# A change to a kernel

A Trainium2 kernel in Tile. Each change is traced through the code before it is run; then its result is given, and at the end why.

## The inputs

From the reference program:

~~~python
D_MODEL = 1024
BATCH = 1
SEQ = 512
DEPTH = 2
CHUNK = 64
Q_BLOCK = 128
NORM_EPS = 1e-6
N_MIXERS = 2
N_GDN_LAYERS = (DEPTH + 1) // 2
N_MLA_LAYERS = DEPTH // 2
GDN_K_HEADS = D_MODEL // 128
GDN_V_HEADS = 2 * GDN_K_HEADS
GDN_HEAD_K = 128
GDN_HEAD_V = 128
GDN_CONV = 4
GDN_KEY_DIM = GDN_K_HEADS * GDN_HEAD_K
GDN_VAL_DIM = GDN_V_HEADS * GDN_HEAD_V
GDN_CONV_DIM = 2 * GDN_KEY_DIM + GDN_VAL_DIM
GDN_IN_DIM = GDN_CONV_DIM + GDN_VAL_DIM + 2 * GDN_V_HEADS
MLA_HEADS = D_MODEL // 128
MLA_Q_RANK = 3 * D_MODEL // 8
MLA_KV_RANK = D_MODEL // 4
MLA_NOPE = 128
MLA_ROPE = 64
MLA_V = 128
MLA_IN_DIM = MLA_Q_RANK + MLA_KV_RANK + MLA_ROPE
ROPE_BASE = 10000.0
D_FF = -(-8 * D_MODEL // (3 * 256)) * 256
kernel_name = "hybrid_gdn_mla_chunk_causal_trunk"
_drawn_inputs = setup_inputs
def setup_inputs(seed: int = 0) -> dict:
    key = jax.random.key(seed)
    ks = jax.random.split(key, 24)
    f32 = jnp.float32
    def dense(k, shape, fan_in):
        return jax.random.normal(k, shape, f32) * fan_in ** -0.5
    def gain(k, shape):
        return 1.0 + 0.02 * jax.random.normal(k, shape, f32)
    x = jax.random.normal(ks[0], (BATCH, SEQ, D_MODEL), f32)
    offsets = jax.random.randint(ks[1], (BATCH, 1), 0, 128) * CHUNK
    positions = (offsets + jnp.arange(SEQ, dtype=jnp.int32)[None, :]).astype(jnp.int32)
    dt = jnp.exp(jax.random.uniform(ks[7], (N_GDN_LAYERS, GDN_V_HEADS), f32,
                                    math.log(1e-3), math.log(1e-1)))
    return {
        "x": x,
        "positions": positions,
        "norm_mix": gain(ks[2], (DEPTH, D_MODEL)),
        "norm_ffn": gain(ks[3], (DEPTH, D_MODEL)),
        "gdn_w_in": dense(ks[4], (N_GDN_LAYERS, D_MODEL, GDN_IN_DIM), D_MODEL),
        "gdn_conv_w": dense(ks[5], (N_GDN_LAYERS, GDN_CONV, GDN_CONV_DIM), GDN_CONV),
        "gdn_a_log": jnp.log(jax.random.uniform(ks[6], (N_GDN_LAYERS, GDN_V_HEADS), f32, 1.0, 16.0)),
        "gdn_dt_bias": dt + jnp.log(-jnp.expm1(-dt)),
        "gdn_out_norm": gain(ks[8], (N_GDN_LAYERS, GDN_HEAD_V)),
        "gdn_w_out": dense(ks[9], (N_GDN_LAYERS, GDN_VAL_DIM, D_MODEL), GDN_VAL_DIM),
        "mla_w_in": dense(ks[10], (N_MLA_LAYERS, D_MODEL, MLA_IN_DIM), D_MODEL),
        "mla_q_norm": gain(ks[11], (N_MLA_LAYERS, MLA_Q_RANK)),
        "mla_w_q_up": dense(ks[12], (N_MLA_LAYERS, MLA_Q_RANK, MLA_HEADS * (MLA_NOPE + MLA_ROPE)), MLA_Q_RANK),
        "mla_kv_norm": gain(ks[13], (N_MLA_LAYERS, MLA_KV_RANK)),
        "mla_w_kv_up": dense(ks[14], (N_MLA_LAYERS, MLA_KV_RANK, MLA_HEADS * (MLA_NOPE + MLA_V)), MLA_KV_RANK),
        "mla_w_out": dense(ks[15], (N_MLA_LAYERS, MLA_HEADS * MLA_V, D_MODEL), MLA_HEADS * MLA_V),
        "ffn_w_gate_up": dense(ks[16], (DEPTH, D_MODEL, 2 * D_FF), D_MODEL),
        "ffn_w_down": dense(ks[17], (DEPTH, D_FF, D_MODEL), D_FF),
        "final_norm": gain(ks[18], (D_MODEL,)),
    }
def setup_inputs(seed=0):
    import zlib
    import numpy as np
    out = dict(_drawn_inputs(seed))
    spreads = {}
    factors = {'norm_ffn': 3.139,
     'gdn_out_norm': 4.427,
     'mla_q_norm': 8.0,
     'mla_kv_norm': 8.0,
     'final_norm': 2.906}
    for name, (base, spread) in spreads.items():
        noise = np.random.default_rng([zlib.crc32(name.encode()), seed]).standard_normal(out[name].shape)
        drawn = base * np.exp(spread * noise) if base else spread * noise
        out[name] = __import__('jax').numpy.asarray(drawn.astype(out[name].dtype))
    for name, factor in factors.items():
        out[name] = (out[name] * factor).astype(out[name].dtype)
    return out
~~~

## The kernel

This version passes the check below. Parts that the changes do not touch are left out, as marked.

~~~python
import math
from contextlib import ExitStack
import numpy as np
import concourse.bass as bass
import concourse.tile as tile
from concourse import mybir
from concourse.masks import make_identity
from concourse._compat import with_exitstack
F32 = mybir.dt.float32
F32R = mybir.dt.float32r
I32 = mybir.dt.int32
AF = mybir.ActivationFunctionType
ALU = mybir.AluOpType
AX = mybir.AxisListType
P = 128
T = 512
D = 1024
KT = D // P
WST = 3
WK = 4
FRONT = (0, 1) * 8
EARLY = 6
SPARE = (2.2, 4.2)
DOWN = ((0, 8), (8, 7), (15, 7))
EPS = 1e-6
DFF = 2816
FT = DFF // P
CH = 64
NCH = T // CH
KH = 8
VH = 16
QR = 3
KVR = 2
RD = 64
PI_LO = 3.1415925
SCALE = 192.0 ** -0.5
def _view(t, off, dims):
    return bass.AP(tensor=t.tensor, offset=t.offset + off, ap=[t.ap[0]] + dims)
@with_exitstack
def tile_trunk(ctx, tc, x, positions, norm_mix, norm_ffn, gdn_w_in, gdn_conv_w, gdn_a_log,
# ... lines 41 to 46 left out
    cp = ctx.enter_context(tc.tile_pool(name="cp", bufs=1))
    wp = ctx.enter_context(tc.tile_pool(name="wp", bufs=2))
    bp = ctx.enter_context(tc.tile_pool(name="bp", bufs=1))
    sp = ctx.enter_context(tc.tile_pool(name="sp", bufs=2))
    pp = ctx.enter_context(tc.tile_pool(name="pp", bufs=2, space=bass.MemoryType.PSUM))
    dp = ctx.enter_context(tc.tile_pool(name="dp", bufs=1, space=bass.MemoryType.DRAM))
    T2_BUFS = 7
    PS_BUFS = {"mm": 2, "sm": 2, "aa": 2, "st": 2}
    def psum(tag, shape=(P, T)):
        return pp.tile(list(shape), F32, name="ps_" + tag, tag=tag, bufs=PS_BUFS[tag])
    def temp(shape, dtype=F32):
        return sp.tile(list(shape), dtype, name="temp", tag="t2", bufs=T2_BUFS)
    def slot(shape, tag, dtype=F32):
        return bp.tile(list(shape), dtype, name="slot_" + tag, tag=tag)
    ident = cp.tile([P, P], F32, name="ident")
    make_identity(nc, ident)
    ones = cp.tile([P, P], F32, name="ones")
    dve.memset(ones, 1.0)
    neghalf = cp.tile([P, 8], F32, name="neghalf")
    dve.memset(neghalf, -0.5)
    x_rows = slot([P, 4, D], "z0")
    mix_rows, gain_rows, conv_rows = temp([16, P]), temp([30, P]), temp([P, P])
    for t in range(4):
        sync.dma_start(x_rows[:, t], x[0, t * P:(t + 1) * P, :])
        if t == 1:
            sync.dma_start(mix_rows, norm_mix.rearrange("l (r p) -> (l r) p", p=P))
    ba_w = temp([P, KT, 32])
    sync.dma_start(ba_w, gdn_w_in[0][:, 6144:6176].rearrange("(k p) c -> p k c", p=P))
    gains = cp.tile([P, 46], F32, name="gains")
    convw = cp.tile([P, 4, 32], F32, name="convw")
    hcol = cp.tile([64, 2], F32, name="hcol")
    ps = psum("aa")
    pe.transpose(ps[:, 0:16], mix_rows, ident[:16, :16])
    dve.tensor_copy(gains[:, 0:16], ps[:, 0:16])
    def load_tables():
        sync.dma_start(conv_rows, gdn_conv_w[0].rearrange("k (t p) -> (k t) p", p=P))
        sync.dma_start(hcol[32:48, 0:1], gdn_a_log[0].rearrange("(h o) -> h o", o=1))
        sync.dma_start(hcol[32:48, 1:2], gdn_dt_bias[0].rearrange("(h o) -> h o", o=1))
        sync.dma_start(gain_rows[0:16, :], norm_ffn.rearrange("l (r p) -> (l r) p", p=P))
        for r0, n, src in ((16, 8, final_norm), (24, 3, mla_q_norm[0]), (27, 2, mla_kv_norm[0]),
                           (29, 1, gdn_out_norm[0])):
            sync.dma_start(gain_rows[r0:r0 + n, :], src.rearrange("(r p) -> r p", p=P))
    def turn_tables():
        ps = psum("aa")
        pe.transpose(ps[:, 0:P], conv_rows, ident)
        dve.tensor_copy(convw, ps[:, 0:P].rearrange("p (k t) -> p k t", k=4))
        ps = psum("aa")
        pe.transpose(ps[:, 0:30], gain_rows, ident[:30, :30])
        dve.tensor_copy(gains[:, 16:46], ps[:, 0:30])
    def gain(row):
        return gains[:, row:row + 1]
    def split(hi, lo, src):
        act.activation(hi, src, AF.Copy)
        return dve.tensor_tensor(lo, src, hi.bitcast(F32), op=ALU.subtract)
    def after(first, then):
        tc.add_manual_dep(then.ins, first.ins.name, mybir.DependencyInfo(
            mybir.DependencyClass.NoSync, mybir.DependencyReason.DATA))
    order, loaded, parted, room, last_split = [], [], [], [], [None]
    def load_next():
        src, nk = order.pop(0)
        st = wp.tile([P, KT, P], F32, name="wst", tag="wst", bufs=WST)
        sync.dma_start(st[:, :nk], src.rearrange("(k p) c -> p k c", p=P))
        loaded.append((st, nk))
    def split_next():
        st, nk = loaded.pop(0)
        pair = ([], [])
        for k0 in range(0, nk, WK):
            n = min(WK, nk - k0)
            if room:
                hi, lo = room.pop(0)
            else:
                hi = wp.tile([P, WK, P], F32R, name="whi", tag="whi", bufs=2 * KT // WK)
                lo = wp.tile([P, WK, P], F32R, name="wlo", tag="wlo", bufs=2 * KT // WK)
            last_split[0] = split(hi[:, :n], lo[:, :n], st[:, k0:k0 + n])
            for part, t in zip(pair, (hi, lo)):
                part.extend(t[:, i] for i in range(n))
        parted.append(pair)
    def weights():
        while order and len(loaded) + len(parted) < 3:
            load_next()
        while loaded and len(parted) < 2:
            split_next()
        return parted.pop(0)
    def columns(src, tiles):
        return [(src[:, t * P:(t + 1) * P], KT) for t in tiles]
    def ffn_units(layer):
        wg, wd = ffn_w_gate_up[layer], ffn_w_down[layer]
        return (columns(wg, [t for m in range(FT) for t in (m, FT + m)])
                + [(wd[k0 * P:(k0 + nk) * P, m * P:(m + 1) * P], nk)
                   for m in range(KT) for k0, nk in DOWN])
    def mm3(o, ah, al, bh, bl, start, stop):
        pe.matmul(o, lhsT=ah, rhs=bh, start=start, stop=False)
        pe.matmul(o, lhsT=ah, rhs=bl, start=False, stop=False)
        return pe.matmul(o, lhsT=al, rhs=bh, start=False, stop=stop)
    def dense(o, w, nk, rh, rl, k0=0, start=True, stop=True):
        for k in range(nk):
            last = mm3(o, w[0][k], w[1][k], rh[k0 + k], rl[k0 + k],
                       start and k == 0, stop and k == nk - 1)
        return last
    def rstd(ssq, n, scale):
        ms = sp.tile([P, 4], F32, name="ms", tag="ms")
        r = sp.tile([P, 4], F32, name="r", tag="rs", bufs=3)
        dve.tensor_scalar(ms[:, :n], ssq, scale, EPS, op0=ALU.mult, op1=ALU.add)
        pool.tensor_tensor(r[:, :n], ms[:, :n], neghalf[:, :n], op=ALU.pow)
        return r
    def token_sum(acc):
        ps = psum("aa")
        for t in range(4):
            pe.matmul(ps[:, t:t + 1], lhsT=acc[:, t * P:(t + 1) * P], rhs=ones[:, 0:1],
                      start=True, stop=True)
        return ps[:, 0:4]
    def spread(r):
        diag = temp([P, 4, P])
        dve.tensor_tensor(diag, ident.unsqueeze(1).broadcast_to([P, 4, P]),
                          r.unsqueeze(2).broadcast_to([P, 4, P]), op=ALU.mult)
        ps = psum("aa")
        pe.matmul(ps, lhsT=ones, rhs=diag.rearrange("p a b -> p (a b)"), start=True, stop=True)
        rb = sp.tile([P, T], F32, name="rb", tag="rb", bufs=2)
        act.activation(rb, ps, AF.Copy)
        return rb
    def add_square(acc, src, first):
        if first:
            act.activation(acc, src, AF.Square)
        else:
            sq = temp([P, T])
            act.activation(sq, src, AF.Square)
            dve.tensor_tensor(acc, acc, sq, op=ALU.add)
    def new_acc():
        return sp.tile([P, T], F32, name="acc", tag="acc", bufs=1)
    def new_h():
        pair = (bp.tile([P, KT, T], F32R, name="h_hi", tag="h_hi"),
                bp.tile([P, KT, T], F32R, name="h_lo", tag="h_lo"))
        return tuple([t[:, k] for k in range(KT)] for t in pair)
    def gained(h, kt, src, row):
        act.activation(h[0][kt], src, AF.Copy, scale=gain(row))
        return dve.scalar_tensor_tensor(h[1][kt], src, gain(row), h[0][kt].bitcast(F32),
                                        op0=ALU.mult, op1=ALU.subtract)
    h = new_h()
    banks = [psum(tag) for tag in ("mm", "sm", "st", "aa") for _ in range(2)]
    ssq = sp.tile([P, 2, 4], F32, name="ssq", tag="ssq")
# ... lines 187 to 208 left out
        last = gained(h, k, banks[k], k)
    gdn = ExitStack()
    gp = gdn.enter_context(tc.tile_pool(name="gp", bufs=2, reuse_waits="tile"))
    w_in = gdn_w_in[0]
    GH = KH // 2
    qks = [slot([P, GH, NCH, 2, CH], "q%d" % g) for g in range(2)]
    qkh = [qks[kh // GH][:, kh % GH] for kh in range(KH)]
    turn, last_mm = [0], [None]
    def project(tags=("mm", "mm")):
        turn[0] += 1
        ps = psum(tags[turn[0] % len(tags)])
        w = weights()
        last_mm[0] = dense(ps, w, KT, h[0], h[1])
        return ps
    def conv(ct, dst, tags=("mm", "st")):
        ps = project(tags)
        y = temp([P, T])
        act.activation(y, ps, AF.Copy, scale=convw[:, 3, ct:ct + 1])
        for s in (1, 2, 3):
            dve.scalar_tensor_tensor(y[:, s:], ps[:, :T - s], convw[:, 3 - s, ct:ct + 1],
                                     y[:, s:], op0=ALU.mult, op1=ALU.add)
        act.activation(dst, y.rearrange("p (c t) -> p c t", c=NCH), AF.Silu)
        return last_mm[0]
# ... lines 232 to 246 left out
    ps = psum("mm")
    dense(ps, [[t[:, k] for k in range(KT)] for t in (bah, bal)], KT, h[0], h[1])
    turn_tables()
    gb_d = dp.tile([2, VH, T], F32, name="gb_d")
    row = temp([64, T])
# ... lines 252 to 264 left out
    def vec(name):
        return gp.tile([P, CH], F32, name=name, tag=name, bufs=1)
# ... lines 267 to 270 left out
    eG, kd = vec("eG"), vec("kd")
    act.activation(eG, G, AF.Exp)
    act.activation(kd, G, AF.Exp, scale=-1.0, bias=G[:, CH - 1:CH])
    dec = bp.tile([P, 3, 32, 32], F32, name="dec", tag="s12")
    H = CH // 2
    def g_i(t):
        return _view(t, 0, [[H, 2], [0, H], [1, H]])
    def g_j(t):
        return _view(t, 0, [[H, 2], [1, H], [0, H]])
# ... lines 280 to 285 left out
    qsum = gp.tile([P, KH, NCH], F32, name="qsum", tag="qsum", bufs=1)
    kk_d = dp.tile([KH, NCH, CH, CH], F32, name="kk_d")
    qk_d = dp.tile([KH, NCH, CH, CH], F32, name="qk_d")
    def gather(dst, src, kh):
        pool.dma_start(dst[kh * 16:(kh + 1) * 16, :],
                       bass.AP(tensor=src.tensor, offset=src.offset,
                               ap=[[0, 2], [CH * CH, NCH], [1, CH * CH]]))
    def gram_k(kh):
        ps = psum("sm")
        for c in range(NCH):
            k = qkh[kh][:, c, 0]
            rows, cols = slice(c % 2 * CH, (c % 2 + 1) * CH), slice(c // 2 * CH, (c // 2 + 1) * CH)
            pe.matmul(ps[rows, cols], lhsT=k, rhs=k, start=True, stop=True)
        sg = temp([P, NCH // 2, CH])
        act.activation(sg, ps[:, 0:4 * CH].rearrange("p (c i) -> p c i", i=CH), AF.Copy)
        pool.dma_start(kk_d[kh].rearrange("(a b) j i -> (b j) a i", b=2), sg)
        gather(gm, kk_d[kh], kh)
    def gram_q(kh):
        ps = psum("sm")
        for c in range(NCH):
            pe.matmul(ps[:, c * CH:(c + 1) * CH], lhsT=qkh[kh][:, c].rearrange("p a b -> p (a b)"),
                      rhs=qkh[kh][:, c, 1], start=True, stop=True)
        sg = temp([P, NCH, CH])
        rows = ps.rearrange("p (c i) -> p c i", i=CH)
        act.activation(sg[:CH], rows[:CH], AF.Copy)
        dve.tensor_tensor(sg[CH:], rows[CH:], ident[CH:, CH:].unsqueeze(1).broadcast_to([CH, NCH, CH]), op=ALU.mult)
        dve.tensor_reduce(qsum[CH:, kh], sg[CH:], op=ALU.add, axis=AX.X)
        pool.dma_start(qk_d[kh].rearrange("c j i -> j c i"), sg[:CH])
        gather(qm, qk_d[kh], kh)
    for kh in range(KH):
        projected = conv(8 + kh, qkh[kh][:, :, 0])
        if kh:
            with tc.issue_after(projected.ins):
                gram_k(kh - 1)
    def blocks(t):
        return (_view(t, 0, [[H * CH + H, 2], [CH, H], [1, H]]), _view(t, H, [[CH, H], [1, H]]))
    def project_v(g, dst, tags):
        for i in range(2 * GH):
            vt = 2 * GH * g + i
            yield conv(16 + vt, dst[:, i // 2, :, i % 2], tags)
    def project_z(g, dst, tags):
        for i in range(2 * GH):
            ps = project(tags)
            act.activation(dst[:, i], ps, AF.Silu)
            yield last_mm[0]
    vs, zs, og, ol = [None] * 2, [None] * 2, [None] * 2, [None] * 2
    def units():
        for kh in range(KH):
            conv(kh, qkh[kh][:, :, 1])
            with tc.issue_after(last_mm[0].ins):
                if kh:
                    gram_q(kh - 1)
                else:
                    gram_k(KH - 1)
            yield 0
        vs[0] = slot([P, GH, NCH, 2, CH], "v0")
        zs[0] = slot([P, 2 * GH, T], "z0")
        va, za = (f(0, t, ("mm", "st")) for f, t in ((project_v, vs[0]), (project_z, zs[0])))
        for i, kind in enumerate(FRONT):
            next(za if kind else va)
            if i == 0:
                with tc.issue_after(last_mm[0].ins):
                    gram_q(KH - 1)
            yield kind
        vs[1] = slot([P, GH, NCH, 2, CH], "v1")
        for _ in project_v(1, vs[1], ("mm", "st")):
            yield 0
    fill = units()
    def dense_tiles(n):
        for _ in range(n):
            next(fill)
    def scratch(shape, name):
        return dp.tile(list(shape), F32, name=name)
    u_d, t_d, pa_d, pb_d, pc_d = (scratch([P, H, H], n) for n in ("u_d", "t_d", "pa_d", "pb_d", "pc_d"))
    qm_d = scratch([P, CH, CH], "qm_d")
    pm = slot([P, 2, H, H], "s8")
    after(last, pool.memset(pm, 0.0))
    pool.memset(_view(pm, 0, [[H * H, 2], [H + 1, H]]), 1.0)
    dense_tiles(EARLY)
    d01, d2 = blocks(gm)
    b2, s1n, vbc = vec("b2"), vec("s1n"), vec("vbc")
    sums, rkq, nt = (gp.tile([P, 2, CH], F32, name=n, tag=n, bufs=1) for n in ("sums", "rkq", "nt"))
    rk = rkq[:, 0]
    def flip(v):
        two = gp.tile([P, 2, CH], F32, name="two", tag="two", bufs=1)
        dve.tensor_copy(two, v.unsqueeze(1).broadcast_to([P, 2, CH]))
        ps = psum("aa")
        with tc.issue_after(last_mm[0].ins):
            pe.transpose(ps[:, 0:P], two.rearrange("p a b -> p (a b)"), ident)
        return ps
    def stacked(ps, name):
        t = gp.tile([P, KH, NCH], F32, name=name, tag=name, bufs=1)
        pv = ps[:, 0:P].rearrange("p (k h c) -> p k h c", k=KH, h=2)
        for hh in range(2):
            dve.tensor_copy(t[hh * CH:(hh + 1) * CH], pv[hh * CH:(hh + 1) * CH, :, hh])
        return t
    def flat(ps, name):
        t = gp.tile([P, P], F32, name=name, tag=name, bufs=1)
        dve.tensor_copy(t, ps[:, 0:P])
        return t
    turned, scan_in = {}, {}
    def inverse():
        sk, lk = sums[:, 0], nt[:, 0]
        dve.tensor_scalar(sk, _view(gm, 0, [[CH + 1, CH]]), 1e-6, None, op0=ALU.add)
        dve.reciprocal(b2, sk)
        dve.tensor_tensor(b2, b2, beta, op=ALU.mult)
        dve.tensor_tensor(d01, d01, dec[:, 0:2], op=ALU.mult)
        yield 3.3
        dve.tensor_tensor(d01, d01, g_i(b2), op=ALU.mult)
        yield 2.3
        dve.tensor_tensor(d2, d2, dec[:, 2], op=ALU.mult)
        dve.tensor_tensor(d2, d2, b2[:, H:].unsqueeze(1).broadcast_to([P, H, H]), op=ALU.mult)
        pool.dma_start(u_d, d2)
        pool.affine_select(out=dec[:, 0:2], in_=dec[:, 0:2], compare_op=ALU.is_ge, fill=0.0, base=0,
                           pattern=[[0, 2], [-1, H], [1, H]], channel_multiplier=0)
        yield 2.4
        for j in range(H - 1):
            n, w = j + 1, H - 1 - j
            tv = temp([P, 2, H * H // 4])[:, :, :n * w].rearrange("p b (c i) -> p b c i", c=n)
            dve.tensor_tensor(tv, pm[:, :, 0:n, j:j + 1].broadcast_to([P, 2, n, w]),
                              _view(gm, j * CH + j + 1, [[H * CH + H, 2], [0, n], [1, w]]), op=ALU.mult)
            dve.tensor_tensor(pm[:, :, 0:n, j + 1:H], pm[:, :, 0:n, j + 1:H], tv, op=ALU.subtract)
            yield 0.4 + 4 * n * w / 960
        for i in range(2):
            t11 = temp([P, H // 2, H])
            dve.tensor_copy(t11, pm[:, 0].rearrange("p c j -> p j c")[:, i * H // 2:(i + 1) * H // 2])
            pool.dma_start(t_d[:, i * H // 2:(i + 1) * H // 2], t11)
        pool.dma_start(pb_d, pm[:, 1])
        pool.dma_start(pa_d, pm[:, 0])
        yield 1.3
    def vectors():
        qs = sums[:, 1]
        dve.tensor_scalar(qs[CH:], qsum[CH:].rearrange("p k c -> p (k c)"), 1e-6, None, op0=ALU.add)
        dve.tensor_copy(qs[:CH], qs[CH:])
        act.activation(nt, sums, AF.Ln)
        act.activation(rkq, nt, AF.Exp, scale=-0.5)
        dve.tensor_tensor(nt, rkq, rkq, op=ALU.mult)
        dve.tensor_tensor(nt, nt, sums, op=ALU.mult)
        dve.tensor_scalar(nt, nt, -0.5, 1.5, op0=ALU.mult, op1=ALU.add)
        dve.tensor_tensor(rkq, rkq, nt, op=ALU.mult)
        yield 1.5
        dve.tensor_scalar(rq.rearrange("p k c -> p (k c)"), rkq[:, 1], P ** -0.5, None, op0=ALU.mult)
        dve.tensor_tensor(rqs, rq, rq, op=ALU.mult)
        dve.tensor_scalar(rqs, rqs, 1.0 / P, None, op0=ALU.mult)
        dve.tensor_tensor(vbc, beta, rk, op=ALU.mult)
        dve.scalar_tensor_tensor(s1n, b2, -1.0, eG, op0=ALU.mult, op1=ALU.mult)
        yield 0.8
        for name, v in (("eGt", eG), ("s1t", s1n), ("kdt", kd)):
            turned[name] = flat(flip(v), name)
            yield 0.6
        ps = psum("aa")
        with tc.issue_after(last_mm[0].ins):
            pe.matmul(ps[:, 0:P], lhsT=_view(ident, CH - 1, [[0, P]]), rhs=turned["eGt"], start=True, stop=True)
        turned["eglt"] = flat(ps, "eglt")
        turned["vbt"] = stacked(flip(vbc), "vbt")
        yield 1.0
        q01, q2 = blocks(qm)
        dve.tensor_tensor(q01, q01, dec[:, 0:2], op=ALU.mult)
        yield 2.2
        dve.tensor_tensor(q2, q2, dec[:, 2], op=ALU.mult)
        pool.memset(_view(qm, H * CH, [[CH, H], [1, H]]), 0.0)
        pool.dma_start(qm_d, qm.rearrange("p (j i) -> p j i", j=CH))
        so = slot([P, 2, 2, GH, P], "s12")
        pool.memset(so, 0.0)
        scan_in["bd"] = so[:, 0], so[:, 1]
        yield 1.2
    rq = gp.tile([P, KH, NCH], F32, name="rq", tag="rq", bufs=1)
    rqs = gp.tile([P, KH, NCH], F32, name="rqs", tag="rqs", bufs=1)
    inv, vec_work = inverse(), vectors()
    owed = 0.0
    def spend(work, us):
        nonlocal owed
        owed += us
        with tc.issue_after(last_split[0].ins):
            while owed > 0:
                cost = next(work, None)
                if cost is None:
                    return False
                owed -= cost
        return True
    for _ in range(KH - EARLY):
        spend(inv, SPARE[0])
        dense_tiles(1)
    for i, kind in enumerate(FRONT):
        if i >= 8:
            spend(vec_work, SPARE[kind] / 2)
            spend(inv, SPARE[kind] / 2)
        else:
            spend(inv, SPARE[kind])
        dense_tiles(1)
    spend(inv, 1000.0)
    spend(vec_work, 1000.0)
    eGt, s1t, kdt, eglt, vbt = (turned[n] for n in ("eGt", "s1t", "kdt", "eglt", "vbt"))
    bdp_t, bdq_t = scan_in["bd"]
    dense_tiles(2)
# ... lines 481 to 483 left out
    dense_tiles(2)
    def merge(a, b, dst, scale):
        for hb in range(2):
            ps = psum("sm")
            for i in range(16):
                for q in range(4):
                    rows = slice(q * H, (q + 1) * H)
                    g = hb * 16 + i
                    pe.matmul(ps[rows, i * H:(i + 1) * H], lhsT=mg[rows, a, g], rhs=mg[rows, b, g],
                              start=True, stop=True)
            act.activation(mg[:, dst, hb * 16:(hb + 1) * 16], ps.rearrange("p (g i) -> p g i", g=16),
                           AF.Copy, scale=scale)
    with tc.issue_after(last_mm[0].ins):
        merge(0, 1, 3, 1.0)
    dense_tiles(1)
    with tc.issue_after(last_mm[0].ins):
        merge(3, 2, 0, -1.0)
    sync.dma_start(pc_d.rearrange("(g q) j i -> (q j) g i", q=4), mg[:, 0])
    dense_tiles(2)
    sb = slot([P, 4 * GH, P], "s8")
    S = sb[:, :2 * GH]
    oc = sb[:, 2 * GH:].rearrange("p (z k) d -> p z k d", z=2)
    pa_v, pb_v, pc_v, q_v = (t.rearrange("(k h c) j i -> h c j k i", k=KH, h=2)
                             for t in (pa_d, pb_d, pc_d, qm_d))
    W = GH * P
    def load_chunk(g, c):
        z = c % 2
        ks = slice(g * GH, (g + 1) * GH)
        bdp, bdq = bdp_t[:, z], bdq_t[:, z]
        for hh in range(2):
            lo, hi = slice(hh * CH, hh * CH + H), slice(hh * CH + H, (hh + 1) * CH)
            for rows, cols, src in ((lo, lo, pa_v), (hi, hi, pb_v), (lo, hi, pc_v)):
                sync.dma_start(bdp[rows, :, cols], src[hh, c][:, ks])
            both = slice(hh * CH, (hh + 1) * CH)
            sync.dma_start(bdq[both, :, both], q_v[hh, c][:, ks])
        return bdp, bdq
    def half(hh):
        return slice(hh * CH, (hh + 1) * CH)
    def heads(t):
        return t[:, 0:W].rearrange("p (k d) -> p k d", k=GH)
    def scan_chunk(g, c):
        bdp, bdq = load_chunk(g, c)
        qk, vT = qks[g], vs[g]
        k0 = g * GH
        inst = lambda k, hh: slice((2 * (k0 + k) + hh) * NCH + c, (2 * (k0 + k) + hh) * NCH + c + 1)
        def cols(t, hh, rows):
            return t.rearrange("p (k h c) -> p k h c", k=KH, h=2)[rows, k0:k0 + GH, hh, c:c + 1].broadcast_to([CH, GH, P])
        def wide(t):
            return t[:, k0:k0 + GH, c:c + 1].broadcast_to([P, GH, P])
        def duo(k2, t):
            return t[:, 2 * k2:2 * k2 + 2]
        def stage(lhs, rhs, evac):
            ps = psum("sm")
            for k2 in range(GH // 2):
                for k in (2 * k2, 2 * k2 + 1):
                    pe.matmul(ps[:, k * P:(k + 1) * P], lhsT=lhs[:, k], rhs=rhs[:, k],
                              start=True, stop=True)
                evac(k2, duo(k2, heads(ps)))
        ps = psum("sm")
        for k in range(GH):
            pe.transpose(ps[:, k * P:(k + 1) * P], vT[:, k, c].rearrange("p a b -> p (a b)"), ident)
        vb = sp.tile([P, GH, P], F32, name="vb", tag="rb", bufs=2)
        dve.tensor_tensor(vb, heads(ps), wide(vbt), op=ALU.mult)
        if c < NCH - 1:
            ps = psum("sm")
            for k in range(GH):
                pe.transpose(ps[0:CH, k * P:(k + 1) * P], qk[:, k, c, 0], ident)
            ks = temp([P, GH, P])
            for hh in range(2):
                dve.tensor_tensor(ks[half(hh)], heads(ps)[0:CH], cols(kdt, hh, slice(0, CH)), op=ALU.mult)
        o_c = oc[:, c % 2]
        rr = vb
        if c:
            rr = temp([P, GH, P])
            for k2 in range(GH // 2):
                ps = psum("aa")
                for k in (2 * k2, 2 * k2 + 1):
                    kS = ps[:, (k % 2) * 2 * P:(k % 2 + 1) * 2 * P]
                    pe.matmul(kS, lhsT=qk[:, k, c].rearrange("p a b -> p (a b)"),
                              rhs=S[:, 2 * k:2 * k + 2].rearrange("p a b -> p (a b)"), start=True, stop=True)
                    for hh in range(2):
                        dve.scalar_tensor_tensor(rr[half(hh), k], kS[0:CH, hh * P:(hh + 1) * P],
                                                 s1t[0:CH, inst(k, hh)], vb[half(hh), k],
                                                 op0=ALU.mult, op1=ALU.add)
                        act.activation(o_c[half(hh), k], kS[CH:P, hh * P:(hh + 1) * P], AF.Copy,
                                       scale=eGt[CH:P, inst(k, hh)])
        vn = temp([P, GH, P])
        stage(bdp, rr, lambda k2, ps: act.activation(duo(k2, vn), ps, AF.Copy))
        if c < NCH - 1:
            st = [psum("st") for _ in range(2)]
            for k in range(GH):
                for hh in range(2):
                    new = st[hh][:, k * P:(k + 1) * P]
                    pe.matmul(new, lhsT=ks[half(hh), k], rhs=vn[half(hh), k], start=True, stop=True)
                    if c:
                        dve.scalar_tensor_tensor(S[:, 2 * k + hh], S[:, 2 * k + hh], eglt[:, inst(k, hh)],
                                                 new, op0=ALU.mult, op1=ALU.add)
                    else:
                        dve.tensor_copy(S[:, 2 * k + hh], new)
        if c:
            stage(bdq, vn, lambda k2, ps: dve.tensor_tensor(duo(k2, o_c), duo(k2, o_c), ps, op=ALU.add))
        else:
            stage(bdq, vn, lambda k2, ps: act.activation(duo(k2, o_c), ps, AF.Copy))
        return o_c
    squared = [None]
    def scan_norm(g, c, o_c):
        k0 = g * GH
        ss = gp.tile([P, GH], F32, name="ss", tag="ss")
        for k in range(GH):
            junk = gp.tile([P, P], F32, name="junk2", tag="junk2", bufs=1)
            squared[0] = act.activation(junk, o_c[:, k], AF.Square, accum_out=ss[:, k:k + 1])
        rn = gp.tile([P, GH], F32, name="rn", tag="rn")
        dve.tensor_tensor(ss, ss, rqs[:, k0:k0 + GH, c], op=ALU.mult)
        dve.tensor_scalar(ss, ss, EPS, None, op0=ALU.add)
        pool.tensor_tensor(rn, ss, neghalf[:, :GH], op=ALU.pow)
        return rn
    def scan_out(g, c, o_c, rn):
        dve.tensor_tensor(rn, rn, rq[:, g * GH:(g + 1) * GH, c], op=ALU.mult)
        dve.tensor_tensor(o_c, o_c, rn.unsqueeze(2).broadcast_to([P, GH, P]), op=ALU.mult)
        ps = psum("sm")
        for k in range(GH):
            pe.transpose(ps[:, k * P:(k + 1) * P], o_c[:, k], ident)
        zc = zs[g][:, :, c * CH:(c + 1) * CH]
        return dve.scalar_tensor_tensor(zc, ps.rearrange("p (v t) -> p v t", t=CH), gain(45), zc,
                                        op0=ALU.mult, op1=ALU.mult)
    def gate_room(g):
        og[g] = slot([P, 2 * GH, T], "q%d" % g, F32R)
        ol[g] = slot([P, 2 * GH, T], "v%d" % g, F32R)
    def gate(g, heads, tokens):
        split(og[g][:, heads, tokens], ol[g][:, heads, tokens], zs[g][:, heads, tokens])
    zs[1] = slot([P, 2 * GH, T], "z1")
    filler = project_z(1, zs[1], ("mm", "mm"))
    def scan(g, late, between):
        for c in range(NCH):
            o_c = scan_chunk(g, c)
            if late is not None:
                scan_out(*late)
            late = (g, c, o_c, scan_norm(g, c, o_c))
            between(c)
        return late
    def beside(c):
        for _ in range(2 if c < 2 else 1):
            if next(fill, None) is None:
                next(filler, None)
    late = scan(0, None, beside)
    xT = slot([P, KT, T], "z0")
    x_rows = slot([P, 4, D], "h_lo")
    for t in range(4):
        sync.dma_start(x_rows[:, t], x[0, t * P:(t + 1) * P, :])
    def project_out(g, m):
        ps = psum("mm")
        w = weights()
        dense(ps, w, KT, [og[g][:, i] for i in range(KT)], [ol[g][:, i] for i in range(KT)])
        return ps
    def first_out(c):
        ps = project_out(0, c)
        px = psum("sm")
        for t in range(4):
            pe.transpose(px[:, t * P:(t + 1) * P], x_rows[:, t, c * P:(c + 1) * P], ident)
        act.activation(xT[:, c], px, AF.Copy)
        dve.tensor_tensor(xT[:, c], xT[:, c], ps, op=ALU.add)
    def second_half(c):
        if c == 0:
            for _ in filler:
                pass
            gate_room(0)
            for i in range(2 * GH):
                gate(0, i, slice(0, T))
        else:
            first_out(c - 1)
    late = scan(1, late, second_half)
    first_out(KT - 1)
    done = scan_out(*late)
    gate_room(1)
    early, final = slice(0, T - CH), slice(T - CH, T)
    with tc.issue_after(squared[0].ins):
        for i in range(2):
            gate(1, i, early)
        with tc.issue_after(done.ins):
            gate(1, slice(0, 2 * GH), final)
            for i in range(2, 2 * GH):
                gate(1, i, early)
# ... lines 666 to 668 left out
    def finish(m, gain_row):
        if gain_row is not None:
            gained(h, m, xT[:, m], gain_row + m)
        add_square(acc, xT[:, m], m == 0)
    for m in range(KT):
        ps = project_out(1, m)
        dve.tensor_tensor(xT[:, m], xT[:, m], ps, op=ALU.add)
        finish(m, 16)
    def ffn(gain_row, rb):
# ... lines 678 to 684 left out
        for m in range(FT):
            pg, pu = psum("mm"), psum("sm" if m % 2 else "st")
            w = weights()
            dense(pg, w, KT, h[0], h[1])
            w = weights()
            dense(pu, w, KT, h[0], h[1])
            if m == 0:
                rb = rb()
            g = temp([P, T])
            dve.tensor_tensor(g, pg, rb, op=ALU.mult)
            act.activation(g, g, AF.Silu)
            dve.tensor_tensor(g, g, pu, op=ALU.mult)
            split(mh[m], ml[m], g)
        acc = new_acc()
        if gain_row is not None:
            h = new_h()
        for m in range(KT if gain_row is not None else KT - 1):
# ... lines 702 to 713 left out
    def outward(m):
        g = temp([P, T])
        act.activation(g, xT[:, m], AF.Copy, scale=gain(32 + m))
        ps = psum("sm" if m % 2 else "st")
        for t in range(4):
            pe.transpose(ps[:, t * P:(t + 1) * P], g[:, t * P:(t + 1) * P], ident)
        act.activation(y_rows[:, :, m * P:(m + 1) * P], ps.rearrange("p (t c) -> p t c", t=4), AF.Copy)
# ... lines 721 to 726 left out
        for half in range(2):
# ... lines 728 to 756 left out
    def norm_scale():
        return spread(rstd(token_sum(acc), 4, 1.0 / D))
    ffn(8, norm_scale)
    mla = ExitStack()
    mp = mla.enter_context(tc.tile_pool(name="mp", bufs=2, reuse_waits="tile"))
    pos = temp([P, T], I32)
    sync.dma_start(pos, bass.AP(tensor=positions.tensor, offset=positions.offset, ap=[[0, P], [1, T]]))
    freq = cp.tile([P, 2], F32, name="freq")
# ... lines 765 to 770 left out
    PI = math.pi
    MAGIC = 12582912.0
# ... lines 773 to 778 left out
    for name, shift in (("cosT", PI / 2), ("sinT", 0.0)):
        n = temp([P, T])
        tb = mp.tile([P, T], F32, name=name, tag=name, bufs=1)
# ... lines 782 to 801 left out
    def latent(t0, n, dst, gain_row, width):
        nonlocal acc, rb1
        lacc = temp([P, T])
        for m in range(n):
# ... lines 806 to 811 left out
            add_square(lacc, raw[:, t0 + m], m == 0)
        def scale():
            rb = spread(rstd(token_sum(lacc), 4, 1.0 / width))
            for m in range(n):
                y = raw[:, t0 + m]
                dve.scalar_tensor_tensor(y, y, gain(gain_row + m), rb, op0=ALU.mult, op1=ALU.mult)
                split(dst[:, 0, m], dst[:, 1, m], y)
        return scale
    def rotate(ps, rb):
        u = temp([P, T])
        v = temp([P, T])
        for q in range(4):
            a, b = 32 * q, 32 * (q ^ 1)
            dve.tensor_tensor(v[a:a + 32], ps[b:b + 32], sinT[a:a + 32], op=ALU.mult)
        dve.tensor_tensor(u, ps, cosT, op=ALU.mult)
        dve.tensor_tensor(u, u, v, op=ALU.add)
        if rb is not None:
            dve.tensor_tensor(u, u, rb, op=ALU.mult)
        return u
    scale_q = latent(0, QR, cq, 40, QR * P)
    st = wp.tile([P, KT, RD], F32, name="wst_kr", tag="wst", bufs=WST)
# ... lines 833 to 836 left out
    sv = st.rearrange("p k (w e) -> p k e w", e=2)
# ... lines 838 to 859 left out
    def pair_weights(pair):
        pair_w.clear()
        for i in range(2):
            hd = 2 * pair + i
            st = wp.tile([P, KT * P], F32, name="wst", tag="wst", bufs=WST)
# ... lines 865 to 868 left out
            first, second = ([wp.tile([P, WK, P], F32R, name=n, tag=n, bufs=2 * KT // WK)
# ... lines 870 to 879 left out
    def head_q(hd):
        ps = psum("mm")
        dense(ps, pair_w[hd % 2], QR, *lat_q)
        split(kq[:, hd % 2, 0], kq[:, hd % 2, 1], ps)
    def head_k(hd):
        ps = psum("mm")
        dense(ps, [t[QR:] for t in pair_w[hd % 2]], KVR, *lat_kv)
        split(kq[:, hd % 2, 2], kq[:, hd % 2, 3], ps)
    def pair_rope(pair):
        ps = psum("mm")
        dense(ps, [t[5:] for t in pair_w[0]], QR, *lat_q)
        u = rotate(ps, None)
        for i, rows in enumerate((low, high)):
            t = rp[:, (2 * pair + i) % 3]
            for half in (low, high):
                act.activation(t[half, 1], u[rows], AF.Copy)
            dve.tensor_tensor(t[low, 0], u[rows], t[rows, 1].bitcast(F32), op=ALU.subtract)
    def v_weights(half):
        st = wp.tile([P, KVR, 4, P], F32, name="wst", tag="wst", bufs=WST)
        hi, lo = (kq_w[:, i, :, half].rearrange("p k (h c) -> p k h c", h=4) for i in range(2))
        for k in range(KVR):
            sync.dma_start(st[:, k], wkv[k * P:(k + 1) * P, 4 * half:4 * half + 4, 1])
        split(hi, lo, st)
        return hi, lo
    pT = slot([P, 2, 4, T], "z1", F32R)
    def attend(hd):
        z = kq[:, hd % 2]
        q, k, qr = (z[:, 0], z[:, 1]), (z[:, 2], z[:, 3]), rp[:, hd % 3]
        for b in range(4):
# ... lines 909 to 915 left out
            mx = mp.tile([P, 4], F32, name="mx", tag="mx", bufs=4)
            dve.tensor_reduce(mx[:, 0:1], o, op=ALU.max, axis=AX.X)
            dve.tensor_scalar(mx[:, 1:2], mx[:, 0:1], -SCALE, None, op0=ALU.mult)
            p = mp.tile([P, T], F32, name="p", tag="p", bufs=2)
# ... lines 920 to 928 left out
        vs = slice((hd % 4) * P, (hd % 4 + 1) * P)
# ... lines 930 to 971 left out
        ps = psum("mm")
# ... lines 973 to 978 left out
_INS = ["x", "positions", "norm_mix", "norm_ffn", "gdn_w_in", "gdn_conv_w", "gdn_a_log", "gdn_dt_bias",
        "gdn_out_norm", "gdn_w_out", "mla_w_in", "mla_q_norm", "mla_w_q_up", "mla_kv_norm",
        "mla_w_kv_up", "mla_w_out", "ffn_w_gate_up", "ffn_w_down", "final_norm"]
def kernel(**inputs):
# ... lines 983 to 987 left out
    args = [nc.dram_tensor(n, a.shape, mybir.dt.from_np(a.dtype), kind="ExternalInput").ap()
            for n, a in arrays.items()]
    out = nc.dram_tensor("out_y", [1, T, D], F32, kind="ExternalOutput").ap()
# ... lines 991 to 995 left out
~~~

## The check

Each version is built for the chip and then run in the instruction-level simulator with its race detector on. The run must end, and the outputs must be finite and agree with the reference within bounds. A version can fail by a data race, a semaphore race, a deadlock, NaN or inf, wrong values, a read of memory that it has not written, or a refusal by the build. The simulator fills memory that was never written with NaN and refuses most reads of bytes that still belong to an earlier tile. Tile gives a tile its slot at its first write; tiles of one tag take their slots in the order in which the code first writes them, while other ready work may be reordered; a deadlock over slots is found when the kernel is built.

## Change 1, to the kernel above

~~~diff
--- before.py
+++ after.py
@@ -101,6 +101,13 @@
     def after(first, then):
         tc.add_manual_dep(then.ins, first.ins.name, mybir.DependencyInfo(
             mybir.DependencyClass.NoSync, mybir.DependencyReason.DATA))
+    ordered = {"on": False, "last": None}
+    def pin(ins):
+        if ordered["on"]:
+            if ordered["last"] is not None:
+                after(ordered["last"], ins)
+            ordered["last"] = ins
+        return ins
     order, loaded, parted, room, last_split = [], [], [], [], [None]
     def load_next():
         src, nk = order.pop(0)
@@ -135,9 +142,9 @@
                 + [(wd[k0 * P:(k0 + nk) * P, m * P:(m + 1) * P], nk)
                    for m in range(KT) for k0, nk in DOWN])
     def mm3(o, ah, al, bh, bl, start, stop):
-        pe.matmul(o, lhsT=ah, rhs=bh, start=start, stop=False)
-        pe.matmul(o, lhsT=ah, rhs=bl, start=False, stop=False)
-        return pe.matmul(o, lhsT=al, rhs=bh, start=False, stop=stop)
+        pin(pe.matmul(o, lhsT=ah, rhs=bh, start=start, stop=False))
+        pin(pe.matmul(o, lhsT=ah, rhs=bl, start=False, stop=False))
+        return pin(pe.matmul(o, lhsT=al, rhs=bh, start=False, stop=stop))
     def dense(o, w, nk, rh, rl, k0=0, start=True, stop=True):
         for k in range(nk):
             last = mm3(o, w[0][k], w[1][k], rh[k0 + k], rl[k0 + k],
@@ -348,7 +355,7 @@
                     gram_q(KH - 1)
             yield kind
         vs[1] = slot([P, GH, NCH, 2, CH], "v1")
-        for _ in project_v(1, vs[1], ("mm", "st")):
+        for _ in project_v(1, vs[1], ("mm", "mm")):
             yield 0
     fill = units()
     def dense_tiles(n):
@@ -430,15 +437,20 @@
         dve.tensor_tensor(vbc, beta, rk, op=ALU.mult)
         dve.scalar_tensor_tensor(s1n, b2, -1.0, eG, op0=ALU.mult, op1=ALU.mult)
         yield 0.8
-        for name, v in (("eGt", eG), ("s1t", s1n), ("kdt", kd)):
-            turned[name] = flat(flip(v), name)
-            yield 0.6
+        ps = flip(eG)
+        eGf = flat(ps, "eGf")
+        turned["eGt"] = stacked(ps, "eGt")
+        yield 0.9
+        turned["kdt"] = flat(flip(kd), "kdt").rearrange("p (k h c) -> p h k c", k=KH, h=2)
+        yield 0.6
+        for name, v in (("s1t", s1n), ("vbt", vbc)):
+            turned[name] = stacked(flip(v), name)
+            yield 0.7
         ps = psum("aa")
         with tc.issue_after(last_mm[0].ins):
-            pe.matmul(ps[:, 0:P], lhsT=_view(ident, CH - 1, [[0, P]]), rhs=turned["eGt"], start=True, stop=True)
-        turned["eglt"] = flat(ps, "eglt")
-        turned["vbt"] = stacked(flip(vbc), "vbt")
-        yield 1.0
+            pe.matmul(ps[:, 0:P], lhsT=_view(ident, CH - 1, [[0, P]]), rhs=eGf, start=True, stop=True)
+        turned["eglt"] = flat(ps, "eglt").rearrange("p (v c) -> p v c", c=NCH)
+        yield 0.4
         q01, q2 = blocks(qm)
         dve.tensor_tensor(q01, q01, dec[:, 0:2], op=ALU.mult)
         yield 2.2
@@ -521,70 +533,62 @@
         return slice(hh * CH, (hh + 1) * CH)
     def heads(t):
         return t[:, 0:W].rearrange("p (k d) -> p k d", k=GH)
-    def scan_chunk(g, c):
-        bdp, bdq = load_chunk(g, c)
-        qk, vT = qks[g], vs[g]
-        k0 = g * GH
-        inst = lambda k, hh: slice((2 * (k0 + k) + hh) * NCH + c, (2 * (k0 + k) + hh) * NCH + c + 1)
-        def cols(t, hh, rows):
-            return t.rearrange("p (k h c) -> p k h c", k=KH, h=2)[rows, k0:k0 + GH, hh, c:c + 1].broadcast_to([CH, GH, P])
-        def wide(t):
-            return t[:, k0:k0 + GH, c:c + 1].broadcast_to([P, GH, P])
-        def duo(k2, t):
-            return t[:, 2 * k2:2 * k2 + 2]
-        def stage(lhs, rhs, evac):
-            ps = psum("sm")
-            for k2 in range(GH // 2):
-                for k in (2 * k2, 2 * k2 + 1):
-                    pe.matmul(ps[:, k * P:(k + 1) * P], lhsT=lhs[:, k], rhs=rhs[:, k],
-                              start=True, stop=True)
-                evac(k2, duo(k2, heads(ps)))
+    def wide(t, g, c):
+        return t[:, g * GH:(g + 1) * GH, c:c + 1].broadcast_to([P, GH, P])
+    def pairs(t, p):
+        return t[:, 2 * p:2 * p + 2]
+    def prepare(g, c):
+        mats = load_chunk(g, c)
         ps = psum("sm")
         for k in range(GH):
-            pe.transpose(ps[:, k * P:(k + 1) * P], vT[:, k, c].rearrange("p a b -> p (a b)"), ident)
+            pin(pe.transpose(ps[:, k * P:(k + 1) * P], vs[g][:, k, c].rearrange("p a b -> p (a b)"), ident))
         vb = sp.tile([P, GH, P], F32, name="vb", tag="rb", bufs=2)
-        dve.tensor_tensor(vb, heads(ps), wide(vbt), op=ALU.mult)
+        dve.tensor_tensor(vb, heads(ps), wide(vbt, g, c), op=ALU.mult)
+        ks = None
         if c < NCH - 1:
             ps = psum("sm")
             for k in range(GH):
-                pe.transpose(ps[0:CH, k * P:(k + 1) * P], qk[:, k, c, 0], ident)
+                pin(pe.transpose(ps[0:CH, k * P:(k + 1) * P], qks[g][:, k, c, 0], ident))
             ks = temp([P, GH, P])
             for hh in range(2):
-                dve.tensor_tensor(ks[half(hh)], heads(ps)[0:CH], cols(kdt, hh, slice(0, CH)), op=ALU.mult)
-        o_c = oc[:, c % 2]
-        rr = vb
-        if c:
-            rr = temp([P, GH, P])
-            for k2 in range(GH // 2):
-                ps = psum("aa")
-                for k in (2 * k2, 2 * k2 + 1):
-                    kS = ps[:, (k % 2) * 2 * P:(k % 2 + 1) * 2 * P]
-                    pe.matmul(kS, lhsT=qk[:, k, c].rearrange("p a b -> p (a b)"),
-                              rhs=S[:, 2 * k:2 * k + 2].rearrange("p a b -> p (a b)"), start=True, stop=True)
-                    for hh in range(2):
-                        dve.scalar_tensor_tensor(rr[half(hh), k], kS[0:CH, hh * P:(hh + 1) * P],
-                                                 s1t[0:CH, inst(k, hh)], vb[half(hh), k],
-                                                 op0=ALU.mult, op1=ALU.add)
-                        act.activation(o_c[half(hh), k], kS[CH:P, hh * P:(hh + 1) * P], AF.Copy,
-                                       scale=eGt[CH:P, inst(k, hh)])
-        vn = temp([P, GH, P])
-        stage(bdp, rr, lambda k2, ps: act.activation(duo(k2, vn), ps, AF.Copy))
-        if c < NCH - 1:
-            st = [psum("st") for _ in range(2)]
+                dve.tensor_tensor(ks[half(hh)], heads(ps)[0:CH], kdt[0:CH, hh, g * GH:(g + 1) * GH, c:c + 1]
+                                  .broadcast_to([CH, GH, P]), op=ALU.mult)
+        return mats, vb, ks
+    def recall(g, c, vb):
+        both = [psum("aa") for _ in range(2)]
+        for z in range(2):
             for k in range(GH):
                 for hh in range(2):
-                    new = st[hh][:, k * P:(k + 1) * P]
-                    pe.matmul(new, lhsT=ks[half(hh), k], rhs=vn[half(hh), k], start=True, stop=True)
-                    if c:
-                        dve.scalar_tensor_tensor(S[:, 2 * k + hh], S[:, 2 * k + hh], eglt[:, inst(k, hh)],
-                                                 new, op0=ALU.mult, op1=ALU.add)
-                    else:
-                        dve.tensor_copy(S[:, 2 * k + hh], new)
-        if c:
-            stage(bdq, vn, lambda k2, ps: dve.tensor_tensor(duo(k2, o_c), duo(k2, o_c), ps, op=ALU.add))
-        else:
-            stage(bdq, vn, lambda k2, ps: act.activation(duo(k2, o_c), ps, AF.Copy))
-        return o_c
+                    pin(pe.matmul(both[z][half(hh), k * P:(k + 1) * P], lhsT=qks[g][:, k, c, z],
+                                  rhs=S[:, 2 * k + hh], start=True, stop=True))
+        rr = temp([P, GH, P])
+        dve.tensor_tensor(rr, heads(both[0]), wide(s1t, g, c), op=ALU.mult)
+        dve.tensor_tensor(rr, rr, vb, op=ALU.add)
+        dve.tensor_tensor(oc[:, c % 2], heads(both[1]), wide(eGt, g, c), op=ALU.mult)
+        if c < NCH - 1:
+            for p in range(2):
+                sv = S[:, 4 * p:4 * p + 4]
+                pool.tensor_tensor(sv, sv, eglt[:, 2 * GH * g + 4 * p:2 * GH * g + 4 * p + 4, c:c + 1]
+                                   .broadcast_to([P, 4, P]), op=ALU.mult)
+        return rr
+    def products(lhs, rhs):
+        ps = psum("sm")
+        for k in range(GH):
+            pin(pe.matmul(ps[:, k * P:(k + 1) * P], lhsT=lhs[:, k], rhs=rhs[:, k], start=True, stop=True))
+        return heads(ps)
+    def advance(c, ks, vn):
+        for p in range(2):
+            st = psum("st")
+            for k in (2 * p, 2 * p + 1):
+                for hh in range(2):
+                    i = 2 * (k - 2 * p) + hh
+                    pin(pe.matmul(st[:, i * P:(i + 1) * P], lhsT=ks[half(hh), k], rhs=vn[half(hh), k],
+                                  start=True, stop=True))
+            sv, new = S[:, 4 * p:4 * p + 4], st.rearrange("p (v d) -> p v d", d=P)
+            if c:
+                dve.tensor_tensor(sv, sv, new, op=ALU.add)
+            else:
+                dve.tensor_copy(sv, new)
     squared = [None]
     def scan_norm(g, c, o_c):
         k0 = g * GH
@@ -596,13 +600,13 @@
         dve.tensor_tensor(ss, ss, rqs[:, k0:k0 + GH, c], op=ALU.mult)
         dve.tensor_scalar(ss, ss, EPS, None, op0=ALU.add)
         pool.tensor_tensor(rn, ss, neghalf[:, :GH], op=ALU.pow)
-        return rn
-    def scan_out(g, c, o_c, rn):
-        dve.tensor_tensor(rn, rn, rq[:, g * GH:(g + 1) * GH, c], op=ALU.mult)
+        dve.tensor_tensor(rn, rn, rq[:, k0:k0 + GH, c], op=ALU.mult)
         dve.tensor_tensor(o_c, o_c, rn.unsqueeze(2).broadcast_to([P, GH, P]), op=ALU.mult)
+        return g, c, o_c
+    def scan_out(g, c, o_c):
         ps = psum("sm")
         for k in range(GH):
-            pe.transpose(ps[:, k * P:(k + 1) * P], o_c[:, k], ident)
+            pin(pe.transpose(ps[:, k * P:(k + 1) * P], o_c[:, k], ident))
         zc = zs[g][:, :, c * CH:(c + 1) * CH]
         return dve.scalar_tensor_tensor(zc, ps.rearrange("p (v t) -> p v t", t=CH), gain(45), zc,
                                         op0=ALU.mult, op1=ALU.mult)
@@ -613,19 +617,39 @@
         split(og[g][:, heads, tokens], ol[g][:, heads, tokens], zs[g][:, heads, tokens])
     zs[1] = slot([P, 2 * GH, T], "z1")
     filler = project_z(1, zs[1], ("mm", "mm"))
-    def scan(g, late, between):
+    def scan(g, ready, late, between):
         for c in range(NCH):
-            o_c = scan_chunk(g, c)
+            (bdp, bdq), vb, ks, rr = ready
+            vps = products(bdp, rr)
+            vn = temp([P, GH, P])
+            for p in range(2):
+                act.activation(pairs(vn, p), pairs(vps, p), AF.Copy)
             if late is not None:
                 scan_out(*late)
-            late = (g, c, o_c, scan_norm(g, c, o_c))
+            if c < NCH - 1:
+                advance(c, ks, vn)
+            o_c = oc[:, c % 2]
+            ops = products(bdq, vn)
+            if c:
+                dve.tensor_tensor(o_c, o_c, ops, op=ALU.add)
+            else:
+                act.activation(o_c, ops, AF.Copy)
+            ready = None
+            if c < NCH - 1:
+                mats, vb, ks = prepare(g, c + 1)
+                ready = mats, vb, ks, recall(g, c + 1, vb)
+            elif g == 0:
+                mats, vb, ks = prepare(1, 0)
+                ready = mats, vb, ks, vb
+            late = scan_norm(g, c, o_c)
             between(c)
-        return late
+        return ready, late
     def beside(c):
-        for _ in range(2 if c < 2 else 1):
-            if next(fill, None) is None:
-                next(filler, None)
-    late = scan(0, None, beside)
+        if next(fill, None) is None:
+            next(filler, None)
+    ordered.update(on=True, last=last_mm[0])
+    mats, vb, ks = prepare(0, 0)
+    ready, late = scan(0, (mats, vb, ks, vb), None, beside)
     xT = slot([P, KT, T], "z0")
     x_rows = slot([P, 4, D], "h_lo")
     for t in range(4):
@@ -639,9 +663,10 @@
         ps = project_out(0, c)
         px = psum("sm")
         for t in range(4):
-            pe.transpose(px[:, t * P:(t + 1) * P], x_rows[:, t, c * P:(c + 1) * P], ident)
+            pin(pe.transpose(px[:, t * P:(t + 1) * P], x_rows[:, t, c * P:(c + 1) * P], ident))
         act.activation(xT[:, c], px, AF.Copy)
         dve.tensor_tensor(xT[:, c], xT[:, c], ps, op=ALU.add)
+    outs = iter(range(KT))
     def second_half(c):
         if c == 0:
             for _ in filler:
@@ -649,11 +674,13 @@
             gate_room(0)
             for i in range(2 * GH):
                 gate(0, i, slice(0, T))
-        else:
-            first_out(c - 1)
-    late = scan(1, late, second_half)
-    first_out(KT - 1)
+        elif c < NCH - 1:
+            first_out(next(outs))
+    _, late = scan(1, ready, late, second_half)
+    for m in outs:
+        first_out(m)
     done = scan_out(*late)
+    ordered["on"] = False
     gate_room(1)
     early, final = slice(0, T - CH), slice(T - CH, T)
     with tc.issue_after(squared[0].ins):
~~~

### Trace

1. Hunks in order.
- `pin`: chains PE instructions by `after` (NoSync edges) while `ordered["on"]`.
- `mm3`: its matmuls are pinned.
- `project_v(1, ...)`: PSUM tags become ("mm","mm").
- `vectors`: new tile `eGf`; `eGt`, `s1t`, `vbt` are stacked [P,KH,NCH]; `kdt` is viewed "p h k c", `eglt` "p v c"; tag "aa".
- `scan_chunk` splits into `prepare` ("sm", "rb", "t2", `bdp_t`/`bdq_t`), `recall` (two "aa" banks, `rr`, `oc`, GpSimd scaling of `S`), `products` ("sm") and `advance` ("st").
- `scan_norm` takes over the `rn` scaling; `scan_out` is pinned.
- `scan`: chunk c+1 is prepared inside trip c; `beside` runs one unit per trip.
- `first_out`, `second_half`: driven by `outs`; pinning is switched off after `done`.

2. Tables. In `flip`, `two` repeats v, so ps[(a,t), p] = v[p,t] with p = (k,h,c). `stacked` puts head hh on rows hh·64..hh·64+63, giving t[(hh,tok),k,c]. `wide(s1t)` and `wide(eGt)` then match outputs laid out (hh,tok). `flat` writes `eGf` before the `eglt` matmul reads it. `kdt[0:CH,hh,k,c]` names the element the old `cols` named. `eglt` index v = 2·GH·g+4p+i equals the old 2(k0+k)+hh, and the largest is 15 of 16. All are written in `vectors`, which `spend(vec_work, 1000.0)` drains. The one new gp tile is 512 B, and two others shrink to 256 B.

3. Unit counts. `fill` holds 8+16+8 = 32 units. Before the scan, 6+2+16+2+2+1+2 = 31 are used, which leaves v tile 7 of group 1. beside(0) runs it. beside(1..7) run seven `filler` units, and second_half(0) drains the eighth. `prepare(1,0)` reads `vs[1]` in trip c=7, after beside(0). In group 1, `first_out` runs m=0..5 at c=1..6, then 6 and 7 after the scan. The weight order is unchanged. Slot "z0": the last read of `zs[0]` is the gate in second_half(0), and the first write of `xT` comes at c=1.

4. `recall` values. both[0] = k·S, both[1] = q·S. Each matmul has lhsT [128,64] and writes 64 partitions from 0 or 64, 128 columns. K is 128, so these are column tiles of one row tile. Every matmul has start and stop set and overwrites, and the eight cover the whole bank. rr = kS·s1 + vb as before, with one PSUM input per VectorE op. `S` is first written by `advance(0,...)` before recall(g,1) reads it. It is scaled by eglt[c] after the reads and gets `new` added in advance(c), which reproduces S·egl + new. Both GpSimd operands are in SBUF, and `tensor_tensor` on that engine already appears in `rstd`. For group 1, the `tensor_copy` in advance(0) rewrites `S` after the reads of recall(0,7), a tracked write-after-read.

5. `oc` parity. Could recall(c+1) overwrite `oc[:, (c+1)%2]` before chunk c−1 is read out? In trip c, `scan_out(*late)` for c−1 is traced before that write, so the read is ordered first. At the group change, late holds oc[1] from (0,7), and (1,0) writes oc[0]. `load_chunk(c+1)` rewrites parity (c+1)%2, whose last reader was products(bdq) in trip c−1.

6. Slots and the pin chain.
- "sm" (2 slots), trip c: vps, scan_out, ops, v transpose, k transpose, and in group 1 at c=1..6 `px` of `first_out`. Each waits for the readers of an earlier "sm" tile, all traced earlier.
- "aa": `both` takes both slots, freed by VectorE ops traced in the same `recall`.
- "rb": vb(c+1) is read in recall(c+1). At c=0, vb is read by the next trip's products, before a third vb is written.
- "t2" (7 slots): ks, rr and vn per trip, plus one `y`; about four are live at once.

The pin edges follow trace order, and each slot wait points to earlier-traced work, so no cycle forms.

7. `advance`: which bank does each matmul write? The old code had `st = [psum("st") for _ in range(2)]` and wrote `st[hh][:, k * P:(k + 1) * P]`, so hh=0 and hh=1 went to different banks. The new code takes one `st = psum("st")` per p and writes `st[:, i * P:(i + 1) * P]` with `lhsT=ks[half(hh), k]`. Trip c=0, p=0:

| i | k | hh | operand partitions | columns |
|---|---|---|---|---|
| 0 | 0 | 0 | 0–63 | 0–127 |
| 1 | 0 | 1 | 64–127 | 128–255 |
| 2 | 1 | 0 | 0–63 | 256–383 |
| 3 | 1 | 1 | 64–127 | 384–511 |

K is 64 and M is 128. The row tile follows the operands' start partition, so it alternates between 0 and 64. Every output spans partitions 0–127, so all four quadrants of one 2 KiB bank are shared. The values would be right: index i maps to S[4p+i] = S[2k+hh].

8. Is anything ordering i=0 against i=1? The Trainium skill, TensorE: Matmul & The Clock Gate, states that matmuls start and end in program order, but those in different row groups run concurrently, a few nanoseconds apart. The Trainium skill, PSUM — Partial Sum Buffer, states that different row tiles may not access one bank at the same time and that software must synchronise them. It records a collision error when two such writes share a bank × quadrant at four or more columns. The outputs are disjoint columns with no data dependency, and Tile gives two TensorE instructions queue order only. `pin` adds `DependencyClass.NoSync`, which fixes issue order and creates no completion wait. All four matmuls wait on the same `ks` and `vn`: pair p=0 of `vn` is one activation. They therefore issue back to back, and the conflict is present.

9. Does `merge` contradict this? It also puts four row tiles in one bank, but each writes `ps[rows, ...]` with rows q·32..q·32+31, so each row tile has its own quadrant. In `advance` the quadrants coincide, so the two cases differ. The transposes and `products` use K=128, a single row tile.

10. Tail. `squared[0]` and `done` are set as before. Group 1 returns `ready = None`, unused. `mm3` after `ordered["on"] = False` is unpinned. The left-out parts of attend, ffn and latent are not touched by the diff.

11. Weighing. Values, first writes, parity and slots close in steps 2–6, and no build refusal follows from the printed lines. The fault that remains is that of steps 7–8: unsynchronised matmuls from row tiles 0 and 64 into one "st" bank on shared quadrants. It is present on every schedule and is first met in advance(0) of group 0. The forecast is a PSUM bank conflict reported as a data race.

Verdict before the run: it fails with a data race (chance of passing: 10 in 100).

### Result

The version failed with a data race.

~~~text
PsumBankConflict: PSUM bank conflict (core 0): PE WRITE(ps_st_2549) and the earlier PE WRITE(ps_st_2549) both use PSUM bank 6, partitions 0-31, and nothing orders them: the earlier instruction is PE instruction #1397 and engine PE is only synchronized with PE instructions through #1396. PSUM collision: two Tensor Engine matmuls from different row tiles (stationary operands at SBUF partitions 0 and 64, tiling mode 64x128) write the same PSUM bank quadrant (partitions 0-127 and 0-127) without ordering. The PE array runs different row tiles of one tiling mode concurrently; on trn2 this is NRT error 1004 (PSUM_COLLISION) at 4 or more fp32 columns per matmul and silently wrong sums at 1-2 columns.
Prior Instruction I-2550 :  PE Matmult wait:S[Activation_49]>=196 out=[dt.float32@ps_st_2549_set:[[512, 128], [1, 128]]] in=[dt.float32@temp_2546_set:[[512, 64], [1, 128]], dt.float32@temp_2538_set:[[512, 64], [1, 128]]] start_tensor_calc=True stop_tensor_calc=True tile_size=(64, 128) tile_position=(0, 0) 
Current Instruction I-2551 :  PE Matmult wait:S[DVE_49]>=329 out=[dt.float32@ps_st_2549_set+128:[[512, 128], [1, 128]]] in=[dt.float32@temp_2546_set+32768:[[512, 64], [1, 128]], dt.float32@temp_2538_set+32768:[[512, 64], [1, 128]]] start_tensor_calc=True stop_tensor_calc=True tile_size=(64, 128) tile_position=(64, 0) 
~~~

## Trying a fix

Steps 7 and 8 found it: I-2550 and I-2551 are the k=0 matmuls of `advance`, hh=0 and hh=1, at tile positions (0, 0) and (64, 0), both in ps_st_2549, bank 6. A repair must give each hh its own bank.

~~~diff
--- before.py
+++ after.py
@@ -578,12 +578,11 @@
         return heads(ps)
     def advance(c, ks, vn):
-        for p in range(2):
-            st = psum("st")
-            for k in (2 * p, 2 * p + 1):
-                for hh in range(2):
-                    i = 2 * (k - 2 * p) + hh
-                    pin(pe.matmul(st[:, i * P:(i + 1) * P], lhsT=ks[half(hh), k], rhs=vn[half(hh), k],
-                                  start=True, stop=True))
-            sv, new = S[:, 4 * p:4 * p + 4], st.rearrange("p (v d) -> p v d", d=P)
+        st = [psum("st") for _ in range(2)]
+        for k in range(GH):
+            for hh in range(2):
+                pin(pe.matmul(st[hh][:, k * P:(k + 1) * P], lhsT=ks[half(hh), k], rhs=vn[half(hh), k],
+                              start=True, stop=True))
+        for hh in range(2):
+            sv, new = S.rearrange("p (k h) d -> p k h d", h=2)[:, :, hh], heads(st[hh])
             if c:
                 dve.tensor_tensor(sv, sv, new, op=ALU.add)
~~~

Each "st" bank now takes matmuls of one row tile, and its next tile waits for the VectorE read of the last. Two slots suffice. Head 2k+hh maps to column block k of bank hh, so `S` keeps its values. The strided view of `S` crosses both GpSimd halves, which Tile tracks. The main risk is a hidden fault: the eighth `filler` unit reads `h_lo` after the code's first write of `x_rows`, though the build accepted that order. Chance of passing: 82 in 100.

The patched version passed the check.

The run confirms that one bank per hh removes the conflict and that the build and the simulator accept the rest of change 1; the patched version was not run on a chip. The patch cures the fault and adds no wait between matmuls. The "must" before the patch is too strict: a wait for the earlier matmul's completion before a matmul of the other row tile would also meet the rule. It gives up the split by p: the first VectorE update of `S` now follows seven matmuls instead of four and, from c=1 on, needs both GpSimd scalings. The printed lines show no other place to mend.

## Why change 1 failed

The rule that decides the case is in the message and in the Trainium skill, PSUM — Partial Sum Buffer: different row tiles of one tiling mode may not write one bank × quadrant unordered, disjoint columns or not. Before the change `st[hh]` protected these lines, with one bank per half.

A chip would be harmed: message and page agree on error 1004 at four or more columns, and these matmuls write 128 (not run on a chip).

The trace in hindsight. Steps 7 and 8 decided it.

Step 8 is false in "All four matmuls wait on the same `ks` and `vn`": `ks[half(hh)]` is written by two VectorE ops, and I-2551 waits on `DVE_49`>=329, I-2550 on `Activation_49`>=196. Neither orders them against each other.

Step 6's no-cycle conclusion is settled by the build completing, but its reason, "each slot wait points to earlier-traced work", is false on step 3's own count. The eighth `filler` unit, traced in `second_half(0)`, reads `h[1]`, while the code writes `x_rows` into the same slot "h_lo" before that, so the `x_rows` DMA waits for later-traced matmuls. Those matmuls do not need `x_rows`, so no cycle forms, and the patched version passed with that order left as it was.

Step 3's count of 31 units rested on no `dense_tiles` call in the left-out lines, and so does what the try and this section say of the eighth `filler` unit. No second fault showed.

To carry over. When a change regroups matmuls with K below 128 into PSUM tiles, list each operand's start partition per bank: writes from different row tiles of one tiling mode onto the same bank and quadrant need separate PSUM tiles, or a completion wait or an explicit drain between them, since a NoSync edge gives issue order only.
